# Dummy transposes on TensorE to hold its clock up across the end of the projections and the starts of both FFN halves

A Trainium2 kernel in raw Bass, reviewed for correctness before it was run.

## The reference

~~~python
import jax, jax.numpy as jnp
from jax import lax
import numpy as np
D_MODEL = 1024
BATCH = 1
SEQ = 2048
DEPTH = 1
D_LRU = D_MODEL // 2
D_CM = D_MODEL - D_LRU
D_MIX = D_LRU + D_CM
LRU_HEADS = 8
LRU_HEAD_DIM = D_LRU // LRU_HEADS
CM_GROUPS = 8
CONV_SHORT = 4
CONV_LONG = 31
LRU_C = 8.0
D_FF = ((8 * D_MODEL + 3 * 256 - 1) // (3 * 256)) * 256
D_IN = 2 * D_LRU + 2 * D_CM
EPS = 1e-6
kernel_name = "hymba_style_rglru_conformer_hybrid"
def rmsnorm(x, g):
    xf = x.astype(jnp.float32)
    y = xf * lax.rsqrt(jnp.mean(xf * xf, axis=-1, keepdims=True) + EPS)
    return (y * g.astype(jnp.float32)).astype(x.dtype)
def layernorm(x, g, b):
    xf = x.astype(jnp.float32)
    mu = jnp.mean(xf, axis=-1, keepdims=True)
    var = jnp.mean(jnp.square(xf - mu), axis=-1, keepdims=True)
    y = (xf - mu) * lax.rsqrt(var + EPS)
    return (y * g.astype(jnp.float32) + b.astype(jnp.float32)).astype(x.dtype)
def causal_depthwise_conv(x, w, b):
    k = w.shape[0]
    c = x.shape[-1]
    y = lax.conv_general_dilated(
        x, w[:, None, :].astype(x.dtype), window_strides=(1,), padding=[(k - 1, 0)],
        dimension_numbers=('NWC', 'WIO', 'NWC'), feature_group_count=c)
    return y + b.astype(x.dtype)
def _lru_combine(left, right):
    a_l, b_l = left
    a_r, b_r = right
    return a_l * a_r, a_r * b_l + b_r
def rg_lru(x, w_a, b_a, w_x, b_x, lam):
    bsz, s, _ = x.shape
    xh = x.reshape(bsz, s, LRU_HEADS, LRU_HEAD_DIM)
    r = jax.nn.sigmoid(jnp.einsum('bshi,hij->bshj', xh, w_a).reshape(bsz, s, D_LRU) + b_a)
    i = jax.nn.sigmoid(jnp.einsum('bshi,hij->bshj', xh, w_x).reshape(bsz, s, D_LRU) + b_x)
    log_a = -LRU_C * r.astype(jnp.float32) * jax.nn.softplus(-lam.astype(jnp.float32))
    a = jnp.exp(log_a)
    mult = jnp.sqrt(-jnp.expm1(2.0 * log_a))
    b_in = mult * (i * x).astype(jnp.float32)
    _, h = lax.associative_scan(_lru_combine, (a, b_in), axis=1)
    return h.astype(x.dtype)
def setup_inputs(seed: int = 0) -> dict:
    key = jax.random.key(seed)
    ks = jax.random.split(key, 24)
    f32 = jnp.float32
    def nrm(k, shape, fan_in, scale=1.0):
        return jax.random.normal(k, shape, f32) * (scale * fan_in ** -0.5)
    def gain(k, shape):
        return 1.0 + 0.05 * jax.random.normal(k, shape, f32)
    def bias(k, shape):
        return 0.02 * jax.random.normal(k, shape, f32)
    u = jax.random.uniform(ks[9], (DEPTH, D_LRU), f32, 0.9, 0.999)
    a0 = u ** (1.0 / LRU_C)
    lru_lambda = jnp.log(a0) - jnp.log1p(-a0)
    return {
        "x": jax.random.normal(ks[0], (BATCH, SEQ, D_MODEL), f32),
        "norm_mix": gain(ks[1], (DEPTH, D_MODEL)),
        "w_in": nrm(ks[2], (DEPTH, D_MODEL, D_IN), D_MODEL),
        "conv4_w": nrm(ks[3], (DEPTH, CONV_SHORT, D_LRU), CONV_SHORT),
        "conv4_b": bias(ks[4], (DEPTH, D_LRU)),
        "gate_a_w": nrm(ks[5], (DEPTH, LRU_HEADS, LRU_HEAD_DIM, LRU_HEAD_DIM), LRU_HEAD_DIM),
        "gate_a_b": bias(ks[6], (DEPTH, D_LRU)),
        "gate_x_w": nrm(ks[7], (DEPTH, LRU_HEADS, LRU_HEAD_DIM, LRU_HEAD_DIM), LRU_HEAD_DIM),
        "gate_x_b": bias(ks[8], (DEPTH, D_LRU)),
        "lru_lambda": lru_lambda,
        "dw31_w": nrm(ks[10], (DEPTH, CONV_LONG, D_CM), CONV_LONG),
        "dw31_b": bias(ks[11], (DEPTH, D_CM)),
        "cm_ln_g": gain(ks[12], (DEPTH, D_CM)),
        "cm_ln_b": bias(ks[13], (DEPTH, D_CM)),
        "out_norm_lru": gain(ks[14], (DEPTH, D_LRU)),
        "out_norm_cm": gain(ks[15], (DEPTH, D_CM)),
        "w_out": nrm(ks[16], (DEPTH, D_MIX, D_MODEL), D_MIX, 0.5),
        "norm_ffn": gain(ks[17], (DEPTH, D_MODEL)),
        "w_gate": nrm(ks[18], (DEPTH, D_MODEL, D_FF), D_MODEL),
        "w_up": nrm(ks[19], (DEPTH, D_MODEL, D_FF), D_MODEL),
        "w_down": nrm(ks[20], (DEPTH, D_FF, D_MODEL), D_FF, 0.5),
        "norm_final": gain(ks[21], (D_MODEL,)),
    }
def reference(x, norm_mix, w_in, conv4_w, conv4_b, gate_a_w, gate_a_b, gate_x_w, gate_x_b,
              lru_lambda, dw31_w, dw31_b, cm_ln_g, cm_ln_b, out_norm_lru, out_norm_cm,
              w_out, norm_ffn, w_gate, w_up, w_down, norm_final):
    for l in range(DEPTH):
        h = rmsnorm(x, norm_mix[l])
        proj = jnp.einsum('bsd,de->bse', h, w_in[l])
        x_lru = proj[..., :D_LRU]
        g_lru = proj[..., D_LRU:2 * D_LRU]
        v_cm = proj[..., 2 * D_LRU:2 * D_LRU + D_CM]
        g_cm = proj[..., 2 * D_LRU + D_CM:]
        c = causal_depthwise_conv(x_lru, conv4_w[l], conv4_b[l])
        y_lru = rg_lru(c, gate_a_w[l], gate_a_b[l], gate_x_w[l], gate_x_b[l], lru_lambda[l])
        y_lru = y_lru * jax.nn.gelu(g_lru)
        glu = v_cm * jax.nn.sigmoid(g_cm)
        d = causal_depthwise_conv(glu, dw31_w[l], dw31_b[l])
        y_cm = jax.nn.silu(layernorm(d, cm_ln_g[l], cm_ln_b[l]))
        y = jnp.concatenate([rmsnorm(y_lru, out_norm_lru[l]),
                             rmsnorm(y_cm, out_norm_cm[l])], axis=-1)
        x = x + jnp.einsum('bse,ed->bsd', y, w_out[l])
        h = rmsnorm(x, norm_ffn[l])
        f = jax.nn.silu(jnp.einsum('bsd,df->bsf', h, w_gate[l])) * jnp.einsum('bsd,df->bsf', h, w_up[l])
        x = x + jnp.einsum('bsf,fd->bsd', f, w_down[l])
    return rmsnorm(x, norm_final)
_drawn_inputs = setup_inputs
def setup_inputs(seed=0):
    import zlib
    import numpy as np
    out = dict(_drawn_inputs(seed))
    spreads = {}
    factors = {'gate_a_b': 8.0,
     'gate_x_b': 8.0,
     'dw31_b': 4.316,
     'cm_ln_g': 2.988,
     'cm_ln_b': 8.0,
     'out_norm_lru': 4.092,
     'out_norm_cm': 3.473,
     'norm_ffn': 3.088}
    for name, (base, spread) in spreads.items():
        noise = np.random.default_rng([zlib.crc32(name.encode()), seed]).standard_normal(out[name].shape)
        drawn = base * np.exp(spread * noise) if base else spread * noise
        out[name] = __import__('jax').numpy.asarray(drawn.astype(out[name].dtype))
    for name, factor in factors.items():
        out[name] = (out[name] * factor).astype(out[name].dtype)
    return out
~~~

## The kernel before

This version passed the check below.

Parts that the change does not touch are left out, as marked.

~~~python
from contextlib import ExitStack
import concourse.bass as bass
from concourse import mybir
ALU = mybir.AluOpType
ACT = mybir.ActivationFunctionType
F32 = mybir.dt.float32
F32R = mybir.dt.float32r
BF16 = mybir.dt.bfloat16
P = 128
TILE = 512
KIB = 1024
EPS = 1e-6
LRU_C = 8.0
SCRATCH = 1024
def hybrid_block(nc, x, norm_mix, w_in, conv4_w, conv4_b, gate_a_w, gate_a_b, gate_x_w, gate_x_b,
                 lru_lambda, dw31_w, dw31_b, cm_ln_g, cm_ln_b, out_norm_lru, out_norm_cm,
                 w_out, norm_ffn, w_gate, w_up, w_down, norm_final, out):
    S, D = x.shape[1], x.shape[2]
    CH = conv4_b.shape[1]
    NJ = CH // P
    KD = D // P
    KH = KD // 2
    F = w_gate.shape[2]
    TAPS4, TAPS31 = conv4_w.shape[1], dw31_w.shape[1]
    HALF = 2 * TILE
    NH = S // HALF
    NS = HALF // TILE
    NT = S // P
    TPH = HALF // P
    UNITS = NH * NJ
    PPAIRS = 2 * UNITS
    FI = F // P // 2
    WOQ = KD // 2
    HD = gate_a_w.shape[2]
# ... lines 35 to 43 left out
    R_DW, R_DWB = 0, TAPS31
    R_C4 = R_DWB + 1
    R_C4B = R_C4 + TAPS4
    R_BA, R_BX, R_LAM, R_LNG, R_LNB, R_ONL, R_ONC = range(R_C4B + 1, R_C4B + 8)
    NR = R_ONC + 1
    d_scr = nc.dram_tensor("d_scr", [NJ, P, S], F32).ap()
    y_scr = nc.dram_tensor("y_scr", [NJ, P, S], F32).ap()
    h2_scr = nc.dram_tensor("h2_scr", [NH, P, KD, HALF], F32).ap()
    hs_scr = nc.dram_tensor("hs_scr", [4, P, KD // 2, TILE], F32).ap()
    f_scr = nc.dram_tensor("f_scr", [8, FI, P, NH, TILE], F32).ap()
    x2_scr = nc.dram_tensor("x2_scr", [NT, P, D], F32).ap()
    with ExitStack() as ctx:
# ... lines 56 to 58 left out
        def sem(name):
            return ctx.enter_context(nc.semaphore(name))
# ... lines 61 to 123 left out
        def small(name, n, dt=F32):
# ... lines 125 to 127 left out
            return t
        ident = small("ident", P)
        mean_w = small("mean_w", P)
        par = small("par", NJ * NR)
# ... lines 132 to 147 left out
        DOWN_ORDER = (5, 2, 3, 4, 1, 6, 7)
        WD = {1: ((0, 0), (1, 1), ALU.add), 2: ((0, 0),), 3: ((0, 1), (1, 1), ALU.subtract),
              4: ((1, 0), (0, 0), ALU.subtract), 5: ((1, 1),), 6: ((0, 0), (0, 1), ALU.add), 7: ((1, 0), (1, 1), ALU.add)}
        PLUS, MINUS = ALU.add, ALU.subtract
        TO = {1: ((0, 0, PLUS), (1, 1, PLUS)), 2: ((1, 0, PLUS), (1, 1, MINUS)), 3: ((0, 1, PLUS), (1, 1, PLUS)),
              4: ((0, 0, PLUS), (1, 0, PLUS)), 5: ((0, 0, MINUS), (0, 1, PLUS)), 6: ((1, 1, PLUS),), 7: ((0, 0, PLUS),)}
        CHUNKS = ((0, 2), (2, 4), (4, 5), (5, 7), (7, 9), (9, 11))
        assert CHUNKS[-1][1] == FI
        SPP = len(CHUNKS)
        STEPS = [(p, k) for p in range(7) for k in range(SPP)]
# ... lines 158 to 163 left out
        NB = 8
        DONE_PER = SPP - 1 + NB
# ... lines 166 to 175 left out
        ps = [ctx.enter_context(nc.psum_tensor(f"ps{b}", [P, TILE], F32)) for b in range(4)]
        acc = ctx.enter_context(nc.psum_tensor("acc", [P, HALF], F32))
        ps += [acc[:, 0:TILE], acc[:, TILE:HALF]]
        ps += [ctx.enter_context(nc.psum_tensor(f"ps{b}", [P, TILE], F32)) for b in (6, 7)]
# ... lines 180 to 284 left out
        MH = 2 * FI
        MATS = NH * MH
        QUADS = (1, 3, 5, 7)
        N0 = NJ + 1
        FIRST_APART = 1
        EVENS = TAPS31 // 2 + 1
        SUMS_AT, SPLIT_AT = 8, EVENS
        CONV_END = EVENS + 1 + EVENS // 2
        SCAN_AT, CENTRE_AT = CONV_END, 16
        W_OUT_AT = (12, 12, 13, 13)
        INVERSE_AT, SCALE_AT = CONV_END, 3
        CENTRE_AT_LAST, ROW_AT = 13, (14, CONV_END)
        X_EARLY = {NJ - 3: range(TPH, TPH + 3), NJ - 2: range(TPH + 3, NT - 2)}
        X_NORM_AT = {NT - 2: 13, NT - 1: 14}
        X_LO_AT = (10, 11, 12, 14, 15, 16, 17, 19)
        SHORT_AT = 12
        NORM_STEP = {2: 3, 3: 5}
        DIRECT = (0, TPH // 2, TPH // 2 + 1)
        TURNED = {3: (0, 1), 4: (2, 3)}
        TURN_FIRST = {(0, 1, 5): 0, (1, 0, 3): 1, (1, 0, 7): 2, (1, 1, 3): 3}
        TURN_REST_FIRST = {(0, 0, 4): 4, (0, 0, 7): 5, (0, 1, 3): 6, (0, 1, 5): 7}
        TURN_REST = {(0, 0, 0): 4, (0, 0, 4): 5, (0, 1, 0): 6, (0, 1, 4): 7}
        GATES_REST = (0, 0, 5)
        PARAMETERS_AT = (0, 1, 4)
        NORM_BETWEEN = (0, 1, 2)
        LOAD_AT, SUM_AT = 9, (11, 12)
        A_LO_POOL = {(0, 0): 1, (0, 1): 2, (0, 6): 3}
        A_LO_DVE = {(0, 2): 1, (0, 3): 2, (0, 4): 3, (0, 5): 4}
# ... lines 313 to 328 left out
        FOLDS = [(0, "mean"), (0, "lru"), (0, "var"), (1, "var"), (1, "cm")]
# ... lines 330 to 340 left out
        AUX_USES = NT + NS * UNITS
# ... lines 342 to 353 left out
        def _(sp_):
# ... lines 355 to 569 left out
            def next_matrices(h, i, at_step):
                for b in range(2):
                    m = MH * h + 2 * at_step + b
                    sp_.wait_ge(s_t, 4 * m + 4)
                    sp_.wait_ge(s_mlo, 2 * m + 1)
                    load_matrix(b, i + 1) if not isinstance(i, int) else load_matrix(2 * (i + 1) + b)
            for h in range(NH):
# ... lines 577 to 596 left out
                if h + 1 < NH:
                    next_matrices(h, FI - 1, FI - 1)
                    sp_.wait_ge(s_qst, 64 * len(QUADS))
                    for n in range(7):
                        sp_.wait_ge(s_pr[n], MH)
                        source = {0: quarter(1, "A12"), 1: quarter(1, "A11"), 6: quarter(1, "A22")}.get(n)
                        sp_.dma_start(a_raw[n][:, :, :], hs_scr[n - 2] if source is None else source
# ... lines 604 to 655 left out
        def _(pool):
            g = nc.gpsimd
            g.memset(ident[:, :], 0.0).then_inc(s_init, 1)
            g.memset(ones[:, :], 1.0).then_inc(s_init, 1)
            g.memset(eps[:, :], EPS).then_inc(s_init, 1)
            pool.wait_ge(s_init, 1)
            g.affine_select(out=ident[:, :], in_=ident[:, :], compare_op=ALU.not_equal, fill=1.0, base=0,
                            pattern=[[-1, P]], channel_multiplier=1).then_inc(s_init, 1)
            g.memset(mean_w[:, :], 1.0 / CH).then_inc(s_init, 1)
# ... lines 665 to 862 left out
            for h in range(NH):
                first = MH * h
                for i in range(1 if h else QUADS[-1] + 2):
                    if h:
# ... lines 867 to 876 left out
                with pool.Fori(1 if h else QUADS[-1] + 2, FI - 1) as i:
                    gate_block(2 * i + first, i + FI * h)
                    up_block(2 * i + first + 1, i + FI * h, h)
                gate_block(first + MH - 2, FI * (h + 1) - 1)
                up_block(first + MH - 1, FI * (h + 1) - 1, h, last=h + 1 == NH)
            pool.wait_ge(s_fsd, 2 * NH * FI)
            f_low(1)
# ... lines 884 to 888 left out
        def _(act):
# ... lines 890 to 917 left out
            def squares_cm(m):
                act.wait_ge(s_dc, m + 1)
                a.activation(nsq[m][:, :, :], nd[m][:, :, :], ACT.Square).then_inc(s_sq, 1)
            def norm_std(m, bank):
                act.wait_ge(s_var, m + 1)
                a.activation(nrs[m][:, :], ps[bank], ACT.Sqrt, bias=eps[:, 0:1]).then_inc(s_nstd, 1)
            def norm_rms_lru(m, bank):
                act.wait_ge(s_rm2, m + 1)
                a.activation(rms[:, 8 * m:8 * m + 8:2], ps[bank][:, 0:4], ACT.Sqrt, bias=eps[:, 0:1]).then_inc(s_rsty, 1)
            def norm_rms_cm(m, bank):
                act.wait_ge(s_rm1, m + 1)
                a.activation(rms[:, 8 * m + 1:8 * m + 8:2], ps[bank][:, 0:4], ACT.Sqrt, bias=eps[:, 0:1]).then_inc(s_rsts, 1)
            def norm_swish(m, between=None, turned=None):
                act.wait_ge(s_dn, m + 1)
                for j in range(NJ):
                    a.activation(nd[m][:, j], nd[m][:, j], ACT.Silu, scale=col(j, R_LNG), bias=col(j, R_LNB)
                                 ).then_inc(s_ysw, 1)
                if between is not None:
                    y_split(between)
                if turned is not None:
                    h2_copy(turned)
                act.wait_ge(s_ysw, NJ * (m + 1))
                a.activation(nsq[m][:, :, :], nd[m][:, :, :], ACT.Square).then_inc(s_sq2, 1)
            def evacuate(u, st, first, between=()):
                s = u % 2
                cols = slice(st * TILE, (st + 1) * TILE)
# ... lines 944 to 950 left out
                else:
                    if st == 0 and u >= 1:
                        act.wait_ge(s_prod, (TAPS4 - 1) * u)
                    a.copy(xl[:, PAD4 + st * TILE:PAD4 + (st + 1) * TILE], ps[2 * st]).then_inc(s_free[2 * st], 1)
                    if between:
                        x_hi(between[0])
                    if st == NS - 1:
                        tap0(u)
                        if u < UNITS - 1:
                            short_product(u, 1)
                            if between:
                                x_hi(between[1])
                            short_product(u, 2)
                            if between:
                                x_hi(between[2])
                        else:
                            y_split(0)
# ... lines 968 to 1162 left out
            for w in range(NT):
                if w == 1:
                    row_std(1)
                    norm_swish(1, between=DIRECT[1], turned=0)
                    h2_copy(1)
                if 4 <= w < NT - 1:
# ... lines 1169 to 1205 left out
            BANK_Y, BANK_Z, BANK_X = ps[4], ps[0], (ps[5], ps[1])
# ... lines 1207 to 1301 left out
            for h in range(NH):
                if h:
                    gate_block(MH, FI, h, starts=1)
                    up_block(MH + 1, FI, h, first=True)
                with act.Fori(1, FI - 1) as i:
                    gate_block(2 * i + MH * h, i + FI * h, h)
                    up_block(2 * i + MH * h + 1, i + FI * h, h)
                gate_block(MH * (h + 1) - 2, FI * (h + 1) - 1, h)
                up_block(MH * (h + 1) - 1, FI * (h + 1) - 1, h, ends=h)
            def final_row(e, r):
                n = NB * (1 - r) + e
# ... lines 1313 to 1335 left out
        def _(dve):
# ... lines 1337 to 1411 left out
            gate_weights_lo()
            def norm_centre(m, bank):
                dve.wait_ge(s_mean, m + 1)
                v.tensor_tensor(nd[m][:, :, :], nd[m][:, :, :], ps[bank][:, None, :].broadcast_to([P, NJ, TILE]),
                                ALU.subtract).then_inc(s_dc, 1)
            def norm_inverse(m):
# ... lines 1418 to 1442 left out
            def w_out_lo(n):
# ... lines 1444 to 1449 left out
                ins.then_inc(s_wlo, 1)
            def add_row(w, between=None):
                if w == 4:
                    norm_rms(1)
# ... lines 1454 to 1457 left out
                for group in range(2):
                    if group and between:
                        between()
                    for dh in range(2):
                        e = 2 * group + dh
# ... lines 1463 to 1644 left out
            BANK_X = (ps[5], ps[1])
# ... lines 1646 to 1734 left out
                    weight_sum(m + 1, 1, n, count)
                sum12(m, i, 0, 1, True)
                a_low(1, 6)
                sum22(m, i, 0, 1, True)
                hidden21(i - 1, 0)
                for n in range(2):
                    f_sum(n, i - 1, 0)
                f_sum6(i - 1, 0)
                f_sum(2, i - 1, 0)
                f_sum2(i - 1, 0)
            matrix_block(0, 0, 0, 0, first=True, count=1, early=(4, 5))
            matrix_block(1, 0, 1, 0, first=True, count=2)
            for h in range(NH):
                if h:
                    second_half_block(MH, FI, FI + 1)
                    matrix_block(MH + 1, FI, 1, h, first=True, count=FI + 2)
                else:
                    matrix_block(2, 1, 0, h, count=2, second=True)
                    matrix_block(3, 1, 1, h, count=3)
                with dve.Fori(1 if h else 2, FI - 1) as i:
                    matrix_block(2 * i + MH * h, i + FI * h, 0, h, count=i + FI * h + 1)
                    matrix_block(2 * i + MH * h + 1, i + FI * h, 1, h, count=i + FI * h + 2)
                matrix_block(MH * (h + 1) - 2, FI * (h + 1) - 1, 0, h, count=FI * (h + 1))
                matrix_block(MH * (h + 1) - 1, FI * (h + 1) - 1, 1, h, count=FI * (h + 1) + 1, last=h + 1 == NH,
                             early=(0, 1) if h + 1 < NH else (), late=(2, 3) if h + 1 < NH else ())
            hidden21(NH * FI - 1, 1)
            f_sum6(NH * FI - 1, 1)
            f_sum(2, NH * FI - 1, 1)
            f_sum2(NH * FI - 1, 1)
            DOWN = (2, 3, 6, 7, 4, 5, 0, 1)
            def wd_sum(j):
                m, (c0, c1) = DOWN_ORDER[STEPS[j][0]], step_chunks(j)
                if len(WD[m]) > 1:
                    raw = wd_raw[j % 2]
                    dve.wait_ge(s_dld[j % 2], 16 * loads(j))
                    v.tensor_tensor(raw[:, 0, 0:c1 - c0], raw[:, 0, 0:c1 - c0], raw[:, 1, 0:c1 - c0], WD[m][2]
                                    ).then_inc(s_t, 1)
            def down_sums(p, e):
                m = DOWN_ORDER[p]
                dve.wait_ge(s_down, bank_done(p, e))
                if p < 2 and e == 0:
                    dve.wait_ge(s_x2ld[p], 16 * NB)
                for n, (r, dh, op) in enumerate(TO[m]):
                    tile = x2[row_tile(e, r)][:, dh * TILE:(dh + 1) * TILE]
                    ins = v.tensor_tensor(tile, tile, ps[DOWN[e]], op)
                ins.then_inc(s_downf, 1)
            def final_row(e, r):
                n = NB * (1 - r) + e
                tile = x2[row_tile(e, r)]
                if n == 0:
                    dve.wait_ge(s_gmix, 64)
                dve.wait_ge(s_std2, NT + n + 1 + (1 - r))
                step(v.reciprocal(rstd[:, n:n + 1], rstd[:, n:n + 1]))
                v.scalar_tensor_tensor(out=tile[:, :], in0=tile[:, :], scalar=rstd[:, n:n + 1], in1=gfin[:, :],
                                       op0=ALU.mult, op1=ALU.mult).then_inc(s_fsq, 1)
            for j, (p, k) in enumerate(STEPS):
                if j + 2 < len(STEPS):
                    wd_sum(j + 2)
                if k == SPP - 1 and p < 6:
                    for e in range(NB):
                        down_sums(p, e)
                if p == 6:
                    if k == 3:
                        dve.wait_ge(s_dlo, 2 * len(STEPS))
                    for e in {0: (0, 1), 1: (2, 3), 3: (4, 5, 6, 7)}.get(k, ()):
                        final_row(e, 1)
            dve.wait_ge(s_std2, NT + NB + 1)
            v.tensor_tensor(last_row[:, TILE:D], last_row[:, TILE:D], gfin[:, TILE:D], ALU.mult).then_inc(s_fsq, 1)
            for e in range(NB):
                down_sums(6, e)
                if e >= 1:
                    final_row(e - 1, 0)
            dve.wait_ge(s_std2, 2 * NT + 1)
            v.reciprocal(rstd[:, NT - 1:NT], rstd[:, NT - 1:NT]).then_inc(s_fsq, 1)
            dve.wait_ge(s_fsq, NT + 1)
            v.scalar_tensor_tensor(out=last_row[:, 0:TILE], in0=last_row[:, 0:TILE], scalar=rstd[:, NT - 1:NT],
                                   in1=gfin[:, 0:TILE], op0=ALU.mult, op1=ALU.mult).then_inc(s_fsq, 1)
        @block.tensor
        def _(pe):
            def product(bank, lhs, rhs, chunks, start=True, stop=True, before=None, more=False):
                for n, c in enumerate(chunks):
                    if before:
                        before(c)
                    first, last = start and n == 0, stop and n == len(chunks) - 1
                    pe.matmul(bank, lhs[0](c), rhs[0](c), start=first, stop=False, skip_group_check=more)
                    pe.matmul(bank, lhs[0](c), rhs[1](c), start=False, stop=False, skip_group_check=more)
                    mm = pe.matmul(bank, lhs[1](c), rhs[0](c), start=False, stop=last, skip_group_check=more)
                return mm
            def pair(whi, wlo, hhi, hlo, used, tile_ready=None, turn=None):
                for st in range(NS):
                    cols = slice(st * TILE, (st + 1) * TILE)
                    if tile_ready:
                        tile_ready(st)
                    for e in range(2):
                        if used is not None:
                            pe.wait_ge(s_free[2 * st + e], used)
                        product(ps[2 * st + e],
                                (lambda k: whi[:, e, k], lambda k: wlo[:, e, k]),
                                (lambda k: hhi[:, k, cols], lambda k: hlo[:, k, cols]),
                                range(KD), before=turn and (lambda k: turn(st, e, k))).then_inc(s_pair[2 * st + e], 1)
            def turn_x(g):
                pe.wait_ge(s_xn, g + 1)
                for b in range(2):
                    if g >= TPH:
                        free_aux(b, aux_x(g))
                    elif g >= 2:
                        pe.wait_ge(s_hlo, 2 * (g - 2) + b + 1)
                    for k in range(4):
                        c = (4 * b + k) * P
                        mm = pe.transpose(turn_bank(g, b)[:, k * P:(k + 1) * P], xt[xb(g)][:, c:c + P], ident[:, :])
                    mm.then_inc(s_aux_done[b], 1)
            def free_aux(b, use):
                turned = sum(aux_x(g) < use for g in range(NT))
                gates = sum(aux_g(u, st) < use for u in range(UNITS) for st in range(NS))
                if turned:
                    pe.wait_ge(s_hlo, 2 * (turned - 1) + b + 1)
                if gates:
                    pe.wait_ge(s_rr if b == 0 else s_ir, gates)
            def summed(m, what):
                if (m, what) in FOLDS:
                    pe.wait_ge(s_fold, folded(m, what))
                    return (ny if what == "lru" else nsq)[m], 1
                tile, ready = {"mean": (nd[m], s_nld[m]), "lru": (ny[m], s_sqy),
                               "var": (nsq[m], s_sq), "cm": (nsq[m], s_sq2)}[what]
                pe.wait_ge(ready, 32 if what == "mean" else m + 1)
                return tile, NJ
            def norm_rows(m, what, bank, done):
                tile, chunks = summed(m, what)
                for j in range(chunks):
                    mm = pe.matmul(ps[bank], mean_w[:, :], tile[:, j], start=j == 0, stop=j == chunks - 1)
                mm.then_inc(done, 1)
            def norm_columns(m, what, bank, done):
                tile, chunks = summed(m, what)
                for t in range(TILE // P):
                    for j in range(chunks):
                        mm = pe.matmul(ps[bank][:, t:t + 1], tile[:, j, t * P:(t + 1) * P], mean_w[:, 0:1],
                                       start=j == 0, stop=j == chunks - 1)
                mm.then_inc(done, 1)
            def norm_mean(m, bank):
                norm_rows(m, "mean", bank, s_mean)
            def norm_var(m, bank):
                norm_rows(m, "var", bank, s_var)
            def norm_sums_lru(m, bank):
                norm_columns(m, "lru", bank, s_rm2)
            def norm_sums_cm(m, bank):
                norm_columns(m, "cm", bank, s_rm1)
            def keep_clock(n):
                for _ in range(n):
                    pe.transpose(ps[0][:, 0:P], ident[:, :], ident[:, :])
            pe.wait_ge(s_init, 4)
            pe.wait_ge(s_gmix, 16)
            for b in range(2):
                mm = pe.matmul(ps[4 + b], ones[0:1, :], g_line[:, b * TILE:(b + 1) * TILE], start=True, stop=True)
            mm.then_inc(s_part, 1)
            for g, n in enumerate((6, 3, 3, 4)):
                keep_clock(n)
                turn_x(g)
            keep_clock(16)
            def turn_parameters():
                pe.wait_ge(s_par, 16 * 11)
                for j in range(NJ):
                    mm = pe.transpose(ps[3][:, j * NR:(j + 1) * NR], par_rows[0:NR, j * P:(j + 1) * P], ident[0:NR, 0:NR])
                mm.then_inc(s_part, 1)
            def project(q):
                h, r = divmod(q, 2 * NJ)
                pe.wait_ge(s_wlo, q + 1 if q == 0 else FIRST_APART + q + 1)
                def tiles(st):
                    pe.wait_ge(s_hlo, 2 * (h * TPH + (st + 1) * TILE // P) - (q == st == 0))
                    if q == 0 and st == 1:
                        pe.wait_ge(s_parc, 1)
                def turn(st, e, k):
                    if q % 2 == 1 and q > 1 and (st, e, k) == GATES_REST:
                        gates_tile(q // 2 - 1, 1)
                    if q in (2 * N0 + 2, 2 * N0 + 4) and (st, e, k) == NORM_BETWEEN:
                        pe.wait_ge(s_rr, NS * (q // 2 - 1))
                        pe.wait_ge(s_ir, NS * (q // 2 - 1))
                        if q == 2 * N0 + 2:
                            norm_mean(0, 6)
                        else:
                            norm_var(0, 7)
                            norm_sums_lru(0, 6)
                    if q == 0 and (st, e, k) == (0, 0, KH):
                        pe.wait_ge(s_hlo, TPH)
                    if q == 0 and (st, e, k) == (0, 1, 0):
                        pe.wait_ge(s_wlo, FIRST_APART + 1)
                    if q == 0 and (st, e, k) == PARAMETERS_AT:
                        turn_parameters()
                    turns = (TURN_REST if h else TURN_REST_FIRST) if r == 0 else {}
                    if (st, e, k) in turns:
                        turn_x(h * TPH + turns[st, e, k])
                    if r == 2 * NJ - 1 and h + 1 < NH and (st, e, k) in TURN_FIRST:
                        turn_x((h + 1) * TPH + TURN_FIRST[st, e, k])
                pair(w_hi[q % 2], w_lo[q % 2], h_hi, h_lo, q if q else None, tiles if r == 0 else None, turn)
            def gates_ready(u):
                pe.wait_ge(s_clo, u + 1)
                if u == 0:
                    pe.wait_ge(s_gws, 2)
                if u == N0:
                    pe.wait_ge(s_dc, 1)
                if u == N0 + 1:
                    pe.wait_ge(s_rsty, 1)
                    pe.wait_ge(s_nstd, 1)
                if u == N0 + 2:
                    pe.wait_ge(s_rsts, 1)
            def gates_tile(u, st):
                j = u % NJ
                cols = slice(st * TILE, (st + 1) * TILE)
                for e in range(2):
                    free_aux(e, aux_g(u, st))
                    product(ps[6 + e], (lambda c: gw_hi[:, j, e], lambda c: gw_lo[:, j, e]),
                            (lambda c: c_hi[:, cols], lambda c: c_lo[:, cols]), range(1)
                            ).then_inc(s_aux_done[e], 1)
            for u in range(UNITS):
                project(2 * u)
                if u >= 1:
                    gates_ready(u - 1)
                    gates_tile(u - 1, 0)
                project(2 * u + 1)
            pe.wait_ge(s_rr, NS * (UNITS - 1))
            norm_sums_cm(0, 6)
            pe.wait_ge(s_free[3], PPAIRS)
            norm_mean(1, 3)
            gates_ready(UNITS - 1)
            gates_tile(UNITS - 1, 0)
            def turn_h2(w):
                pe.wait_ge(s_hn, w + 1)
                for b in range(2):
                    if w:
                        pe.wait_ge(s_h2c, 2 * (w - 1) + b + 1)
                    else:
                        pe.wait_ge(s_nstd if b == 0 else s_rsty, 2)
                    for k in range(4):
                        c = (4 * b + k) * P
                        mm = pe.transpose(ps[6 + b][:, k * P:(k + 1) * P], hn[w % 2][:, c:c + P], ident[:, :])
                    mm.then_inc(s_tr[b], 1)
            for b in range(4):
                pe.wait_ge(s_free[b], PPAIRS)
            def norm_sums(w):
                if w == 4:
                    pe.wait_ge(s_conv31, UNITS)
                    norm_sums_cm(1, 5)
                for m, first in NORM_STEP.items():
                    if w - first == 4:
                        pe.wait_ge(s_nstd, m + 1)
                        norm_sums_cm(m, 5)
            def norm_steps(w):
                for m, first in NORM_STEP.items():
                    if w - first == 1:
                        pe.wait_ge(*((s_conv31, UNITS) if m == 2 else (s_rsty, m)))
                        norm_mean(m, 4)
                    if w - first == 2:
                        pe.wait_ge(s_rsts, m)
                        norm_var(m, 5)
                        if m == 2:
                            pe.wait_ge(s_dc, m + 1)
                            norm_sums_lru(m, 4)
                    if w - first == 3 and m == 3:
                        pe.wait_ge(s_dc, m + 1)
                        norm_sums_lru(m, 4)
            for w in range(NT):
                b = yb(w)
                pe.wait_ge(s_ylo, w + 1)
                for group in range(2):
                    if group:
                        norm_sums(w)
                    if w == 0:
                        pe.wait_ge(s_wlo, FIRST_APART + PPAIRS + WOQ // 2 * (group + 1))
                    for dh in range(2):
                        e = 2 * group + dh
                        if e == 3:
                            norm_steps(w)
                        cols = slice(dh * TILE, (dh + 1) * TILE)
                        if w:
                            pe.wait_ge(s_outf[e], w)
                        elif e == 3:
                            gates_tile(UNITS - 1, 1)
                            pe.wait_ge(s_dc, 2)
                        product(ps[e],
                                (lambda k: y_hi[b][:, k], lambda k: y_lo[b][:, k]),
                                (lambda k: wo_hi[:, k, cols], lambda k: wo_lo[:, k, cols]),
                                range(group * NJ, (group + 1) * NJ)).then_inc(s_out[e], 1)
                if w == 1:
                    free_aux(1, AUX_USES)
                    norm_sums_lru(1, 7)
                    free_aux(0, AUX_USES)
                    norm_var(1, 6)
                for turned in TURNED.get(w, (w - 1,) if 5 <= w < NT - 1 else ()):
                    turn_h2(turned)
            BANKS = [[ps[4], ps[5], ps[0], ps[5], ps[0], ps[5], ps[5]], [ps[4], ps[1], ps[0], ps[1], ps[0], ps[1], ps[1]]]
            def matrix_product(n, m, i, b, new_half=None, first=False):
                if new_half is not None:
                    if (new_half, n) in A_LO_POOL:
                        pe.wait_ge(s_alo_pool, A_LO_POOL[new_half, n])
                    else:
                        pe.wait_ge(s_alo_dve, A_LO_DVE[new_half, n])
                if n == 0:
                    pe.wait_ge(s_mlo, 2 * m + 1)
                    if not (first and b == 0):
                        pe.wait_ge(s_copy, copied(m - 1, "y"))
                elif n == 1:
                    if not first:
                        pe.wait_ge(s_f21 if b else s_silu, i if b else 4 * i)
                elif n == 2:
                    pe.wait_ge(s_mlo, 2 * m + 2)
                    if not (first and b == 0):
                        pe.wait_ge(s_c, summed_quarter(m - 1, "12"))
                else:
                    pe.wait_ge(*((s_c, summed_quarter(m, "11")), (s_copy, copied(m, "p5")),
                                 (s_copy, copied(m, "u2")), (s_c, summed_quarter(m, "22")))[n - 3])
                whi, wlo = ((b_hi, b_lo, n), (b_hi, b_lo, n), (t_hi, t_lo, 0), (t_hi, t_lo, 1), (b_hi, b_lo, 2),
                            (t_hi, t_lo, 2), (t_hi, t_lo, 3))[n][:2]
                c = (0, 1, 0, 1, 2, 2, 3)[n]
                product(BANKS[b][n], (lambda k: whi[b][:, c, k], lambda k: wlo[b][:, c, k]),
                        (lambda k: a_hi[n][:, k], lambda k: a_lo[n][:, k]), range(KH), start=n < 3, more=n >= 3
                        ).then_inc(s_pr[n], 1)
            def two_matrices(m, i, new_half=None, first=False, last=False, next_half=None, between=None):
                for b in range(2):
                    for n in range(1, 6):
                        if between and not b:
                            between(n)
                        matrix_product(n, m + b, i, b, None if b else new_half, first)
                    if b == 0:
                        matrix_product(0, m + 1, i, 1, None, first)
                    elif not last:
                        matrix_product(0, m + 2, i + 1, 0, next_half)
                    matrix_product(6, m + b, i, b, None if b else new_half, first)
            def last_rows(n):
                if n in (4, 5):
                    turn_h2(NT - 6 + n)
                if n == 2:
                    for e in range(2):
                        pe.wait_ge(s_outf[e], NT)
            pe.wait_ge(s_rsty, 4)
            pe.wait_ge(s_rsts, 4)
            matrix_product(0, 0, 0, 0, 0, first=True)
            two_matrices(0, 0, new_half=0, first=True, between=last_rows)
            for h in range(NH):
                if h:
                    two_matrices(MH, FI, new_half=1)
                with pe.Fori(1, FI - 1) as i:
                    two_matrices(2 * i + MH * h, i + FI * h)
                two_matrices(MH * (h + 1) - 2, FI * (h + 1) - 1, last=h + 1 == NH, next_half=None if h else 1)
            DOWN = (2, 3, 6, 7, 4, 5, 0, 1)
            def down_product(j, e, first, last):
                c0, c1 = step_chunks(j)
                s, rows = j % 3, slice(e * P, (e + 1) * P)
                return product(ps[DOWN[e]], (lambda c: f_hi[s][:, c, rows], lambda c: f_lo[s][:, c, rows]),
                               (lambda c: wd_hi[s][:, c], lambda c: wd_lo[s][:, c]),
                               range(c1 - c0), start=first, stop=last)
            def down_step(j):
                p, k = STEPS[j]
                pe.wait_ge(s_dlo, 2 * j + 2)
                for e in range(NB):
                    if j == 0 and e == 4:
                        pe.wait_ge(s_f21, NH * FI)
                    if p and k == 0:
                        pe.wait_ge(s_downf, NB * (p - 1) + e + 1)
                    mm = down_product(j, e, k == 0, k == SPP - 1)
                    if k == SPP - 1:
                        mm.then_inc(s_down, 1)
                if k < SPP - 1:
                    mm.then_inc(s_down, 1)
            for j in range(len(STEPS) - 2):
                down_step(j)
            last = len(STEPS) - 1
            for j in (last - 1, last):
                pe.wait_ge(s_dlo, 2 * j + 2)
            for e in range(NB):
                mm = down_product(last - 1, e, False, False)
                if e == 0:
                    mm.then_inc(s_down, 1)
                down_product(last, e, False, True).then_inc(s_down, 1)
_INS = ["x", "norm_mix", "w_in", "conv4_w", "conv4_b", "gate_a_w", "gate_a_b", "gate_x_w", "gate_x_b",
        "lru_lambda", "dw31_w", "dw31_b", "cm_ln_g", "cm_ln_b", "out_norm_lru", "out_norm_cm", "w_out",
        "norm_ffn", "w_gate", "w_up", "w_down", "norm_final"]
def kernel(**inputs):
    import numpy as np
    from concourse import bacc
    from concourse.bass_utils import run_bass_kernel_spmd
    nc = bacc.Bacc("TRN2", target_bir_lowering=False, num_devices=1, dynamic_dma_scratch_size=SCRATCH)
    arrays, args = {}, []
    for name in _INS:
        a = np.ascontiguousarray(inputs[name])
        arrays[f"in_{name}"] = a
        args.append(nc.dram_tensor(f"in_{name}", a.shape, mybir.dt.from_np(a.dtype), kind="ExternalInput").ap())
    shape = inputs["x"].shape
    args.append(nc.dram_tensor("out_block", shape, F32, kind="ExternalOutput").ap())
    hybrid_block(nc, *args)
    r = run_bass_kernel_spmd(nc, [arrays], core_ids=[0])
    return r.results[0]["out_block"]
~~~

## The change

The tensor engine's clock falls back when the array idles, so the kernel already fills its start-up waits with throw-away transposes of the identity. This change gives `keep_clock` a bank argument and adds filler at three more waits: before the last unit's gates, between the last `turn_h2` calls at the start of the FFN, and in the first block of the second FFN half. Each filler writes 128 columns of a bank meant to be idle, and nothing reads the result. A new `between(6)` call gives the second half one more place for filler.

~~~diff
--- before.py
+++ after.py
@@ -1877,20 +1877,20 @@
             def norm_sums_lru(m, bank):
                 norm_columns(m, "lru", bank, s_rm2)
             def norm_sums_cm(m, bank):
                 norm_columns(m, "cm", bank, s_rm1)
-            def keep_clock(n):
+            def keep_clock(n, bank):
                 for _ in range(n):
-                    pe.transpose(ps[0][:, 0:P], ident[:, :], ident[:, :])
+                    pe.transpose(ps[bank][:, 0:P], ident[:, :], ident[:, :])
             pe.wait_ge(s_init, 4)
             pe.wait_ge(s_gmix, 16)
             for b in range(2):
                 mm = pe.matmul(ps[4 + b], ones[0:1, :], g_line[:, b * TILE:(b + 1) * TILE], start=True, stop=True)
             mm.then_inc(s_part, 1)
             for g, n in enumerate((6, 3, 3, 4)):
-                keep_clock(n)
+                keep_clock(n, 0)
                 turn_x(g)
-            keep_clock(16)
+            keep_clock(16, 0)
             def turn_parameters():
                 pe.wait_ge(s_par, 16 * 11)
                 for j in range(NJ):
                     mm = pe.transpose(ps[3][:, j * NR:(j + 1) * NR], par_rows[0:NR, j * P:(j + 1) * P], ident[0:NR, 0:NR])
@@ -1953,8 +1953,9 @@
             pe.wait_ge(s_rr, NS * (UNITS - 1))
             norm_sums_cm(0, 6)
             pe.wait_ge(s_free[3], PPAIRS)
             norm_mean(1, 3)
+            keep_clock(8, 4)
             gates_ready(UNITS - 1)
             gates_tile(UNITS - 1, 0)
             def turn_h2(w):
                 pe.wait_ge(s_hn, w + 1)
@@ -2054,14 +2055,20 @@
                             between(n)
                         matrix_product(n, m + b, i, b, None if b else new_half, first)
                     if b == 0:
                         matrix_product(0, m + 1, i, 1, None, first)
+                        if between:
+                            between(6)
                     elif not last:
                         matrix_product(0, m + 2, i + 1, 0, next_half)
                     matrix_product(6, m + b, i, b, None if b else new_half, first)
+            def second_half(n):
+                if n in (4, 6):
+                    keep_clock(6 if n == 4 else 10, 7)
             def last_rows(n):
                 if n in (4, 5):
                     turn_h2(NT - 6 + n)
+                    keep_clock(12 if n == 4 else 6, 1)
                 if n == 2:
                     for e in range(2):
                         pe.wait_ge(s_outf[e], NT)
             pe.wait_ge(s_rsty, 4)
@@ -2069,9 +2076,9 @@
             matrix_product(0, 0, 0, 0, 0, first=True)
             two_matrices(0, 0, new_half=0, first=True, between=last_rows)
             for h in range(NH):
                 if h:
-                    two_matrices(MH, FI, new_half=1)
+                    two_matrices(MH, FI, new_half=1, between=second_half)
                 with pe.Fori(1, FI - 1) as i:
                     two_matrices(2 * i + MH * h, i + FI * h)
                 two_matrices(MH * (h + 1) - 2, FI * (h + 1) - 1, last=h + 1 == NH, next_half=None if h else 1)
             DOWN = (2, 3, 6, 7, 4, 5, 0, 1)
~~~

## The check

The check is the build for the chip, then a run in the instruction-level simulator with its race detector on. The run must end, and the outputs must be finite and agree with the reference within bounds. The ways it can end:

A. it passes
B. a data race: two accesses to the same memory (SBUF, PSUM or DRAM) that nothing orders, a PSUM bank conflict among them
C. a semaphore race: a wait that different increments can meet, or an increment or clear that is not ordered with a wait and can change what the wait sees
D. deadlock or hang: instructions wait on each other for ever, whether the build finds the cycle, the simulator stops, or the run times out
E. NaN or inf turns up in an output or on the way
F. wrong values: finite, but they differ from the reference by more than the check allows
G. a read of memory that was never written or still holds another tile's data, or an access out of bounds
H. the build refuses the kernel: no space, an operand or instruction that the hardware rules do not allow, or a check of the builder such as low-precision accumulation
I. the chip stops the program with an error

## The review, before the run

The filler changes no semaphore count: `keep_clock` neither waits nor increments. The only question at each new site is whether the chosen bank is free and whether something already waited for proves it.

**Existing start-up sites, bank 0.** The calls became `keep_clock(n, 0)` and `keep_clock(16, 0)` and emit the same instructions. Safe.

**`last_rows`, bank 1.** At n == 2 the PE waits `s_outf[e]` up to NT for e = 0 and 1, so the output projection's last reads of banks 0 and 1 are over. The fillers come at n = 4 and 5 with b == 0, where the products use `BANKS[0]`, which is banks 4, 5 and 0. Bank 1 is next used at b == 1, n == 1, with `start=n < 3` true, so leftover data and written-bits do no harm. Safe.

**`second_half`, bank 7.** `BANKS` uses only 0, 1, 4 and 5. Bank 7 was last written by `turn_h2(15)` and last read by its copy into h2. The second half's `a_raw` tiles come from those rows, and the PE waits for their low parts through `new_half=1` before n = 4. `DOWN` also starts on banks 2, 3, 6 and 7 without a wait on the bank, which fits their being idle in the FFN after the last `turn_h2` calls. Safe.

**`between(6)`.** `last_rows(6)` matches no branch. For `second_half` it adds ten transposes before product 6. The Strassen sums are in banks 4, 5 and 0, and a transpose into bank 7 clears no bits there. Safe.

**`keep_clock(8, 4)` after `norm_mean(1, 3)`: least trusted.** `ps[4]` is not a separate tensor. `ps += [acc[:, 0:TILE], acc[:, TILE:HALF]]` makes it the first half of `acc`, which is 1024 columns wide, the width of one conv unit.

The accumulation code is among the omitted lines, but the PE's own waits show who owns the bank:
- `norm_steps` waits `(s_conv31, UNITS) if m == 2 else (s_rsty, m)` before `norm_mean(m, 4)`. For m = 3 the wait is for the previous reader of bank 4, so for m = 2 the previous owner is the 31-tap convolution.
- `norm_sums` at w == 4 waits `s_conv31` up to UNITS before `norm_sums_cm(1, 5)`. That sum's input readiness is already covered in `summed`, so this wait can only protect bank 5, the other half of `acc`.
- `norm_mean(1, 3)` waits for `s_free[3]` to use bank 3, which would be odd if 4 or 5 were free then.

UNITS is 8. The filler runs right after project(15), four output rows before the wait for `s_conv31` = 8. The last unit's convolution is in progress then. `CENTRE_AT_LAST` = 13 puts `norm_centre(1)`, which consumes this same `norm_mean(1, 3)`, at step 13 of a convolution whose `CONV_END` is 16 + 1 + 8 = 25. Thus, when the eight transposes issue, VectorE is accumulating into `acc`, or stopped at step 13 with a live partial sum there.

The waits passed by then are `s_rr` up to 14, the data of the norm sums, and `s_free[3]` up to 16. None is an increment made after the last convolution instruction, and VectorE waits for nothing that follows the transposes. The PE write and the VectorE reads and writes of bank 4 are therefore unordered.

The Trainium skill's PSUM page says that TensorE and VectorE on one bank and quadrant at once is a collision error, whichever columns are touched. Here the columns overlap as well: an identity matrix would replace columns 0 to 127 of a partial sum. The race detector should report this before any output is compared.

**Shapes, dtypes, build.** `ps[bank][:, 0:P]` slices an AP as `norm_columns` already does, and the fp32 transpose of `ident` is the existing one. Nothing new for the build to refuse, no new wait that could hang, no uninitialised read. If the race went unreported, wrong values would follow.

Chances: A 10%, B 80%, C 1%, D 1%, E 1%, F 5%, G 1%, H 1%, I 0%.
Forecast: B.

## The result

The version failed with a data race.

~~~text
PsumBankConflict: PSUM bank conflict (core 0): PE WRITE(acc) and the earlier DVE WRITE(acc) both use PSUM bank 4, partitions 0-31, and nothing orders them: the earlier instruction is DVE instruction #504 and engine PE is only synchronized with DVE instructions through #486. Two engines may not access one 2048-byte PSUM bank within the same 32-partition quadrant at the same time, reads included and whether or not their bytes overlap (here partitions 0-127 on DVE and 0-127 on PE): the bank is one single-ported RAM per partition and the hardware does not arbitrate. On trn2 the NEFF runs to completion and NRT reports TRAINIUM_NC_ERROR_TYPE_PSUM_COLLISION (NRT_EXEC_COMPLETED_WITH_ERR, code 1004), a colliding read can return corrupted data and a colliding Activation or DVE write is mostly dropped; measured for every pairing of a PE write, an Activation read or write and a DVE read or write in one block, clean across quadrants and across banks. Order the two with a semaphore wait, or put them on different banks. (neuron-cc's scheduler fences such pairs, in a pass concourse does not run; Tile serializes the accesses to each PSUM bank.)
Prior Instruction I-4704 : DVE TensorScalarPtr wait:S[dve_step]>=419 out=[dt.float32@acc_set:[[1024, 128], [1, 512]]] in=[dt.float32@glu1_183_set+22:[[1056, 128], [2, 512]], dt.float32@par_212_set+154:[[176, 128], [1, 1]], dt.float32@acc_set:[[1024, 128], [1, 512]]] op0=AluOpType.mult reverse0=False op1=AluOpType.add reverse1=False apply_transpose=False is_tensor_scalar_addr=False is_scalar_tensor_tensor=True is_tensor_tensor_scan=False negate_second_output=False  update:S[dve_step]++1
Current Instruction I-7992 :  PE Matmult out=[dt.float32@acc_set:[[1024, 128], [1, 128]]] in=[dt.float32@ident_210_set:[[128, 128], [1, 128]], dt.float32@ident_210_set:[[128, 128], [1, 128]]] start_tensor_calc=True stop_tensor_calc=True is_transpose=True tile_size=(128, 128) tile_position=(0, 0) 
~~~

## The repair

A later version passed the same check. Against the failing version:

~~~diff
--- before.py
+++ after.py
@@ -1948,19 +1948,20 @@
                 project(2 * u)
                 if u >= 1:
                     gates_ready(u - 1)
                     gates_tile(u - 1, 0)
                 project(2 * u + 1)
             pe.wait_ge(s_rr, NS * (UNITS - 1))
             norm_sums_cm(0, 6)
             pe.wait_ge(s_free[3], PPAIRS)
             norm_mean(1, 3)
-            keep_clock(8, 4)
+            pe.wait_ge(s_free[0], PPAIRS)
+            keep_clock(8, 0)
             gates_ready(UNITS - 1)
             gates_tile(UNITS - 1, 0)
             def turn_h2(w):
                 pe.wait_ge(s_hn, w + 1)
                 for b in range(2):
                     if w:
                         pe.wait_ge(s_h2c, 2 * (w - 1) + b + 1)
                     else:
                         pe.wait_ge(s_nstd if b == 0 else s_rsty, 2)
~~~

## Why

The fault is one line of the change, `keep_clock(8, 4)`, placed after `norm_mean(1, 3)` on the PE. The helper issues `pe.transpose(ps[bank][:, 0:P], ident[:, :], ident[:, :])` with no wait of its own.

`ps[4]` is not an idle bank. The line `ps += [acc[:, 0:TILE], acc[:, TILE:HALF]]` makes it the first 512 columns of `acc`, which the 31-tap convolution on VectorE uses as its accumulator.

The tool's two instructions match this. The PE instruction has `ident` for both operands and writes 128 columns of `acc`. The change's other fillers write banks 0, 1 and 7, so it must come from this call. The message does not say which of the eight transposes it is.

The DVE instruction reads `acc`, adds a product and writes 512 columns of `acc`. Its scalar is at `par` offset 154:
- The constants give NR = 31 + 1 + 4 + 1 + 7 = 44, and 154 = 3·44 + 22. So it is tap 22 of channel group j = 3.
- Group 3 belongs to units 3 and 7, and both are odd, which fits `glu1`.
- `norm_mean(1, 3)` reads `nd[1]` after waiting `s_nld[1]` to 32. If that tile is loaded from `d_scr`, as its name and shape suggest, unit 3 was already finished. That leaves unit 7, the last one.

At the filler the PE has passed waits such as `s_rr` up to NS·(UNITS − 1) = 14 and `s_free[3]` up to PPAIRS = 16. By the message, the PE is tied to VectorE only through instruction #486 at that point, while tap 22 is #504. No chain orders the two. Other sites in the kernel wait first: `norm_steps` waits `s_conv31` up to UNITS before `norm_mean(2, 4)`, but that comes at w = 4, after the filler.

The repair replaces the call with two lines. `keep_clock(8, 0)` leaves `acc` alone, which removes the reported pair. `pe.wait_ge(s_free[0], PPAIRS)` makes bank 0 safe to overwrite: in the printed branch, `evacuate` attaches `s_free[2 * st]` to the ScalarE copy out of `ps[2 * st]` (the other branch is left out), and `pair` waits for a count of q before it refills the bank for projection q, so a count of 16 means all sixteen projection results in bank 0 have been released. The next writer of bank 0 in the printed lines is the PE itself, with `product(ps[e], ...)` for e = 0 and its default `start=True`. Leftover identity values therefore do no harm.

This is a cure, not a way to quiet the checker: the write is now in a bank whose last reader has been waited for. The added wait brings forward one that the PE makes later anyway, in `for b in range(4): pe.wait_ge(s_free[b], PPAIRS)`.

The fillers in `last_rows` and `second_half`, the `between(6)` call and the start-up calls stand unchanged in the passing version. They have no part in the fault.

The evidence does not settle whether bank 0 without the new wait would have passed, since the other waits might already order its last copy (not run). It also does not show how far the convolution had gone when the filler ran, beyond tap 22, nor whether any filler actually keeps the clock up.

## On a chip

It could do harm. The Trainium skill's PSUM page says that a TensorE write and a VectorE access to one bank and quadrant at the same time raise an error with status 1004, and that colliding reads can go wrong and colliding VectorE writes are mostly dropped. Even without an overlap in time, the code shows the filler replacing columns 0 to 127 of an accumulator, so any partial sum still live there is lost; whether the two would meet on a chip depends on timing that nothing here shows.

## The review in hindsight

The forecast was right in letter and in place. The deciding step was to resolve `ps[4]` to its storage through `ps += [acc[:, 0:TILE], acc[:, TILE:HALF]]`. The review then found the owner from the waits of the other PE users of `acc`: `s_conv31` up to `UNITS` before `norm_mean(2, 4)` and before `norm_sums_cm(1, 5)`. The message confirms it with a VectorE multiply-add on `acc`, at #504 against a synchronised #486.

Some statements claimed more than the printed lines show, among them "VectorE waits for nothing that follows the transposes" and "VectorE is accumulating into `acc`, or stopped at step 13 with a live partial sum there". Most of the VectorE convolution code is left out, so these were inferences. The message settles the point: the VectorE write came first in the run, so the missing order from it to the PE write was enough.

The remark that bank 3 "would be odd if 4 or 5 were free then" was a hint, not evidence; the `s_conv31` waits carried the argument. Closing banks 1 and 7 by waits the PE had already passed is borne out by the version that passed, in which those fillers remain.

## What to carry to other kernels

A throw-away matmul or transpose is a real PSUM write: before choosing its bank, resolve the bank to its storage, aliases included, and name the last reader and writer on every other engine. At each new site, look for a wait already passed that covers that last access, and compare it with the wait that other users of the same bank make first. Check also that the PE has no open accumulation in the bank and that the next access by another engine is ordered after the filler. A wait on one bank's semaphore, here ScalarE's `s_free[3]`, by itself says nothing certain about another engine's accesses to another bank; look for a wait that covers the last access to the bank being written.
